# A change to a kernel

A Trainium2 kernel in raw Bass. Each change is traced through the code before it is run; then its result is given, and at the end why.

## The inputs

From the reference program:

~~~python
D_MODEL = 1024
BATCH = 1
SEQ = 512
DEPTH = 1
DEC_BATCH = 8
DEC_SEQ = 4
PAST_LEN = 512
PAGE_SIZE = 128
MIX_WIDTH = D_MODEL
HG_HEADS = 4
HG_DIM = (MIX_WIDTH // 2) // HG_HEADS
HG_WIDTH = HG_HEADS * HG_DIM
HG_CHUNK = 32
MB_HEADS = 8
MB_DIM = (MIX_WIDTH - HG_WIDTH) // MB_HEADS
MB_WIDTH = MB_HEADS * MB_DIM
MB_BLOCK = 256
MB_TOPK = 3
MB_QBLK = 64
IN_WIDTHS = (HG_WIDTH, HG_WIDTH, HG_WIDTH, HG_WIDTH, MB_WIDTH, MB_WIDTH, MB_WIDTH)
IN_PROJ = sum(IN_WIDTHS)
MEM_LEN = 256
XA_HEADS = 4
XA_DIM = D_MODEL // XA_HEADS
N_GROUPS = 4
EXP_PER_GROUP = 8
N_EXPERTS = N_GROUPS * EXP_PER_GROUP
EXP_TOPK = 2
D_EXPERT = D_MODEL
MOE_BLK = 128
RMS_EPS = 1e-6
kernel_name = 'hymba_hgrn2_moba_hmoe_step'
~~~

The reference program's inputs, by name, type and shape:

~~~text
x_prompt: float32 [1, 512, 1024]
x_sample: float32 [8, 4, 1024]
state_hgrn: float32 [1, 8, 4, 128, 128]
cache_moba_k: float32 [1, 40, 128, 8, 64]
cache_moba_v: float32 [1, 40, 128, 8, 64]
cache_mem_k: float32 [1, 8, 256, 4, 256]
cache_mem_v: float32 [1, 8, 256, 4, 256]
page_table: int32 [8, 4]
mem_prompt: float32 [1, 256, 1024]
g_mix: float32 [1, 1024]
w_in: float32 [1, 1024, 3584]
hg_lb: float32 [2, 512]
hg_norm: float32 [1, 128]
w_out: float32 [1, 1024, 1024]
g_cross: float32 [1, 1024]
g_mem: float32 [1, 1024]
w_xq: float32 [1, 1024, 1024]
w_xk: float32 [1, 1024, 1024]
w_xv: float32 [1, 1024, 1024]
w_xo: float32 [1, 1024, 1024]
g_ffn: float32 [1, 1024]
w_grp: float32 [1, 1024, 4]
b_grp: float32 [1, 4]
w_exp: float32 [1, 1024, 32]
b_exp: float32 [1, 32]
w1: float32 [1, 32, 1024, 1024]
w3: float32 [1, 32, 1024, 1024]
w2: float32 [1, 32, 1024, 1024]
g_final: float32 [1024]
~~~

## The kernel

This version passes the check below. Parts that the changes do not touch are left out, as marked.

~~~python
from contextlib import ExitStack
import numpy as np
import concourse.bass as bass
from concourse import mybir
F32 = mybir.dt.float32
U32 = mybir.dt.uint32
I32 = mybir.dt.int32
ACT = mybir.ActivationFunctionType
ALU = mybir.AluOpType
AX = mybir.AxisListType.X
P = 128
D = 1024
KC = D // P
SEQ = 512
NT = SEQ // P
NB, NQ = 8, 4
NS = NB * NQ
TOK = SEQ + NS
TILES = [(i, P) for i in range(NT)] + [(NT, NS)]
HG, HD = 4, 128
# ... lines 21 to 26 left out
MT = MEM // P
# ... lines 28 to 33 left out
EPS = 1e-6
# ... lines 35 to 75 left out
OUTS = [("y_prompt", (1, SEQ, D)), ("y_sample", (NB, NQ, D)), ("hg_prompt", (1, 1, HG, HD, HD)),
        ("mk_prompt", (1, 1, SEQ, MB, MD)), ("mv_prompt", (1, 1, SEQ, MB, MD)),
        ("xk_prompt", (1, 1, MEM, XH, XD)), ("xv_prompt", (1, 1, MEM, XH, XD)),
        ("hg_sample", (1, NB, HG, HD, HD)), ("mk_sample", (1, NB, NQ, MB, MD)),
# ... lines 80 to 88 left out
def plan_jobs():
# ... lines 90 to 107 left out
    add("A", "hf", "rows")
    all_of("A", "hf")
    add("A", "hq", "rows")
    all_of("V", "hq")
    add("A", "mq", "rows")
# ... lines 113 to 187 left out
    for half in range(2):
        add("A", "xq", half, "rows")
# ... lines 190 to 235 left out
    def wait_emptied(self, eng, *name):
        who = self.jobs[self.number[name]][1]
        eng.wait_ge(self.emptied[who], self.rank[name] + 1)
# ... lines 239 to 246 left out
class Steps:
    def __init__(self, sem):
        self.sem, self.n = sem, 0
    def did(self, ins):
        ins.then_inc(self.sem, 1)
        self.n += 1
        return self.n
    def settle(self, eng):
        eng.wait_ge(self.sem, self.n)
def step_kernel(nc, a):
    with ExitStack() as ctx:
        def sb(name, shape, dt=F32):
            return ctx.enter_context(nc.sbuf_tensor(name, shape, dt))
        def sem(name):
            return ctx.enter_context(nc.semaphore(name))
        ring = sb("ring", [P, 12, 2, D])
        r_x = sb("r_x", [P, 5 * D])
# ... lines 264 to 266 left out
        gain = sb("gain", [P, D])
        ident = sb("ident", [P, P])
        maskd = sb("maskd", [P, SEQ])
        masko = sb("masko", [P, 3 * P])
        masks = sb("masks", [NS, HG * NS])
        bsel = sb("bsel", [NS, NB])
        scan = sb("scan", [P, TOK])
        alibi = sb("alibi", [P, 2 * SEQ - P])
        sbias = sb("sbias", [P, PAST + 2 * NS])
        mvs = sb("mvs", [NS, 512])
        srows = sb("srows", [P, P])
        before = sb("before", [P, P])
        ones = sb("ones", [P, P])
        iota = sb("iota", [P, P])
        tokid = sb("tokid", [P, 5])
        steps = sb("steps", [P, 8])
        lbl = sb("lbl", [P, 2, HG])
        lb = sb("lb", [P, HG])
        omlb = sb("omlb", [P, HG])
        ghn = sb("ghn", [P, HD])
        ss = sb("ss", [P, 22])
        y0 = sb("y0", [P, 22])
        nt = sb("nt", [P, 4, 22])
        hss = sb("hss", [P, 5, HG])
        hy0 = sb("hy0", [P, 5, HG])
        hnt = nt[:, :, 0:5 * HG].rearrange("p k (i h) -> p k i h", h=HG)
        dl = sb("dl", [P, HG, NCH + NB])
        stat = sb("stat", [P, 4, 2 * NT])
        table = sb("table", [P, NBLK // 2], U32)
        sidx = maskd[:, 0:NE].bitcast(U32)
        store = maskd[:, NE:3 * NE]
        stmp = maskd[:, 3 * NE:4 * NE]
        zeros = sb("zeros", [P, P])
        yidx = sb("yidx", [P, 2, 5], U32)
        ovi = sb("ovi", [1, 1 + XBLK], I32)
        gates = sb("gates", [P, 2, 5])
        psum_t = ctx.enter_context(nc.psum_tensor("psum", [P, 8, 512], F32))
        psum = [psum_t[:, n, :] for n in range(8)]
        tok_rows = nc.dram_tensor("tok_rows", [TOK, D], F32, kind="Internal").ap()
        out_rows = nc.dram_tensor("out_rows", [NBLK * CAP, D], F32, kind="Internal").ap()
        def part(buf, at, *shape):
            n = int(np.prod(shape))
            v = buf[:, at:at + n]
            if len(shape) == 1:
                return v
            names = "abcd"[:len(shape)]
            kw = {c: s for c, s in zip(names[1:], shape[1:])}
            return v.rearrange(f"p ({' '.join(names)}) -> p {' '.join(names)}", **kw)
        flat = ring[:, :, :, :].rearrange("p a b n -> p (a b n)")
        W0, KV, TAIL = 0, 8192, 16384
        wslot = [part(flat, W0 + 4096 * n, KC, 512) for n in range(2)]
        xr = part(r_x, 0, 5, D)
        hT = part(r_h, 0, KC, TOK)
        mixT = part(r_mix, 0, KC, TOK)
        hn = [part(r_c, D * n, D) for n in range(2)]
# ... lines 322 to 342 left out
        state = part(r_x, 2048, 6, HG, HD)
        kdn = part(r_h, 0, NT, HG, HD)
        osq = part(r_mix, 0, 512)
        s0 = part(r_h, 0, NB, HG, HD)
# ... lines 347 to 358 left out
        memx = part(r_c, 4 * TOK, MT, D)
        memT = part(flat, TAIL, KC, MEM)
        memk = part(flat, TAIL + 2048, MT, D)
        memv = part(flat, TAIL + 4096, MT, D)
# ... lines 363 to 367 left out
        xkbuf = [part(flat, TAIL + 2048 * n, MT, D) for n in range(3)]
        xvbuf = [part(flat, KV + 2048 * n, MT, D) for n in range(4)]
# ... lines 370 to 376 left out
        for name, n in (("lg", 5 * 36), ("g8", 40), ("m8", 40), ("i8f", 5), ("ohg", 20), ("ge", 20), ("gw", 5),
                        ("pr", 5 * 32), ("se", 40), ("me", 40), ("ek", 10), ("ex", 5), ("eid", 10),
                        ("m", 2 * 5 * 32), ("ms", 5 * 32), ("cnt", 32), ("big", 32 * 8), ("ovn", 32),
                        ("ove", 32), ("ovs", 32), ("tmp", 2 * 5 * 32), ("rk", 10), ("qk", 10), ("rr", 10),
                        ("ovk", 10), ("sk", 10), ("t1", 10), ("t2", 10), ("ohs", 2 * 5 * NBLK),
                        ("ohr", 2 * 5 * CAP), ("cmp", XBLK * 32), ("exs", XBLK), ("bias", 36), ("wr", KC * 36)):
# ... lines 383 to 385 left out
        i8 = sb("i8", [P, 5, 8], U32)
        xg = part(r_c, 0, D)
        xT = part(r_c, 2048, KC, P)
        he = [part(r_c, 3072 + 512 * n, 512) for n in range(2)]
        h2 = [part(r_c, 4096 + 512 * n, 512) for n in range(2)]
        heT = [part(r_c, 5120 + 512 * n, 4, P) for n in range(2)]
        ys = [part(r_c, 6144 + 512 * n, 512) for n in range(2)]
        yg = [[part(b, at, D) for b, at in pair] for pair in
              (((r_c, 0), (r_c, D)), ((r_c, 2 * D), (r_c, 3 * D)), ((r_c, 4 * D), (r_c, 5 * D)),
               ((r_c, 6 * D), (r_c, 7 * D)), ((r_h, 0), (r_h, D)))]
        J = Banks(nc, psum, sem)
        x_in = [sem(f"x{i}_in") for i in range(5)]
        gain0_in, gain_in = sem("gain0_in"), sem("gain_in")
        const_in = sem("const_in")
        ident_in = sem("ident_in")
        w_in = [sem(f"wslot{n}_in") for n in range(2)]
        mem_in = sem("mem_in")
        s0_in = sem("s0_in")
        k_in = [sem(f"k{n}_in") for n in range(3)]
        v_in = sem("v_in")
        xk_in = [sem(f"xk{n}_in") for n in range(3)]
        xv_in = sem("xv_in")
        xr_in = sem("xr_in")
        rtw_in = sem("router_weights_in")
        rooted = sem("rooted")
        normed = sem("normed")
        exped = sem("exped")
        hgd, hga = sem("hg_exponents"), sem("hg_exps")
        zeroed = sem("zeroed")
        head_ready = sem("head_ready")
        o_gated, o_root, heads_done = sem("o_gated"), sem("o_root"), sem("heads_done")
        qkx_done = sem("qx_and_kdx_done")
        s_max, s_exp, s_share, s_prob = sem("s_max"), sem("s_exp"), sem("s_share"), sem("s_prob")
        qx_done = sem("qx_done")
        sc_full, sc_free = sem("sample_scores_full"), sem("sample_scores_free")
        ss_max, ss_exp, ss_prob = sem("ss_max"), sem("ss_exp"), sem("ss_prob")
        xs_max, xs_exp, xs_prob = sem("xs_max"), sem("xs_exp"), sem("xs_prob")
        xr_new = sem("xr_new")
        r_exp_in, r_exp = sem("router_exp_in"), sem("router_exp")
        onehots, routed = sem("onehots"), sem("routed")
        stored_ids = sem("store_indices")
        out_mk, out_mv, out_s, out_mem, out_s0 = (sem(f"out_{n}") for n in ("mk", "mv", "s", "mem", "s0"))
        rows_out = [sem(f"rows{n}_out") for n in range(2)]
        zeros_out = sem("zeros_out")
        a_step, v_step, p_step = sem("act_step"), sem("dve_step"), sem("pool_step")
        wm_in = [sem(f"moe_w{r}_in") for r in range(12)]
        wm_odd_in = [sem(f"moe_odd_w{r}_in") for r in range(4)]
        up_used, down_used = sem("moe_up_weights_used"), sem("moe_down_weights_used")
        xg_in = sem("xg_in")
        xt_full, xt_free = sem("xt_full"), sem("xt_free")
        up_exp, up_free = sem("up_exp"), sem("up_free")
        ht_full, ht_free = sem("ht_full"), sem("ht_free")
        y_free = sem("y_free")
        dve_moe = sem("dve_moe_steps")
        rows_in = [sem(f"out_rows{n}_in") for n in range(2)]
        late_in = [sem(f"late_rows{n}_in") for n in range(2)]
        moe_done, late_stored = sem("moe_done"), sem("late_stored")
        yg_in = [sem(f"yg{n}_in") for n in range(5)]
# ... lines 444 to 454 left out
        def rows(i):
            return P if i < NT else NS
        def tok(i):
            return slice(P * i, P * i + rows(i))
# ... lines 459 to 467 left out
        def moe_place(r, u):
            if u == 0 or r >= 4:
                return ring[:, r, :, :]
            return part(r_h if r < 2 else r_mix, 2 * D * (r % 2), 2, D)
# ... lines 472 to 478 left out
        def load_pages(eng, pages, dst, pool_name, b, s):
            for j in range(NPG):
                src = a[pool_name][0][bass.ds(pages[b][j], 1)].rearrange("a r h d -> (a r) (h d)")
                eng.dma_start(dst[:, j, :], src).then_inc(s, 16)
        @block.sync
        def _(sp):
            for i in range(NT):
                sp.dma_start(xr[:, i, :], x_rows[:, i, :]).then_inc(x_in[i], 16)
                if i == 0:
                    sp.dma_start(gain[:, :], a["g_mix"].to_broadcast([P, D])).then_inc(gain0_in, 16)
            sp.dma_start(xr[0:NS, NT, :], x_samp).then_inc(x_in[NT], 16)
            def weights(tag):
# ... lines 491 to 494 left out
                src = a[name][0].rearrange("(k p) n -> p k n", p=P)[:, :, 512 * col:512 * (col + 1)]
                sp.dma_start(wslot[n % 2], src).then_inc(w_in[n % 2], 16)
# ... lines 497 to 579 left out
            for i, r in TILES:
                sp.wait_ge(normed, 18 + i)
                sp.dma_start(y_rows[:, i, :] if i < NT else y_samp, yg[i][0][0:r, :]).then_inc(fin_out, 16)
            sp.wait_ge(fin_out, 80)
        @block.gpsimd
        def _(pool):
# ... lines 586 to 591 left out
            pool.dma_start(lbl[:, :, :], a["hg_lb"].rearrange("l (h k) -> k l h", k=HD),
                           allow_slow_non_contiguous=True).then_inc(const_in, 16)
            pool.dma_start(ghn[:, :], a["hg_norm"].to_broadcast([P, HD])).then_inc(const_in, 16)
            pool.memset(zeros[:, :], 0.0).then_inc(p_step, 1)
            pool.wait_ge(p_step, 1)
            n = XBLK * CAP * D // P // P
# ... lines 598 to 607 left out
            pool.dma_start(memx, a["mem_prompt"].rearrange("b (i p) d -> p (b i) d", p=P)).then_inc(mem_in, 16)
            J.wait_filled(pool, "U", NCH - 1)
            pool.dma_start(s0, a["state_hgrn"][0].rearrange("b h k v -> k b h v")).then_inc(s0_in, 16)
            pool.dma_start(gain[:, :], a["g_mem"].to_broadcast([P, D])).then_inc(gain_in, 16)
# ... lines 612 to 614 left out
            pool.dma_start(gain[:, :], a["g_cross"].to_broadcast([P, D])).then_inc(gain_in, 16)
            J.wait_filled(pool, "KT", NB - 1, 3)
            pool.dma_start(xr[:, 0:NT, :], x_rows).then_inc(xr_in, 16)
            pool.dma_start(xr[0:NS, NT, :], x_samp).then_inc(xr_in, 16)
            J.wait_filled(pool, "mem", 3, 1)
            pool.wait_ge(out_mem, 32)
            for b in range(NB):
                if b == 2:
                    pool.wait_ge(normed, 12)
                    pool.dma_start(gain[:, :], a["g_ffn"].to_broadcast([P, D])).then_inc(gain_in, 16)
# ... lines 625 to 633 left out
            pool.dma_start(rt["bias"][:, 0:NG], a["b_grp"].to_broadcast([P, NG])).then_inc(rtw_in, 16)
            pool.dma_start(rt["bias"][:, NG:36], a["b_exp"].to_broadcast([P, NE])).then_inc(rtw_in, 16)
            pool.dma_start(store, a["c_store"]).then_inc(rtw_in, 16)
            pool.wait_ge(normed, 17)
            pool.dma_start(gain[:, :], a["g_final"].to_broadcast([P, D])).then_inc(gain_in, 16)
# ... lines 639 to 650 left out
                    pool.wait_ge(zeros_out, 48)
                    pool.wait_ge(stored_ids, 1)
                pool.indirect_dma_start(half_rows, bass.IndirectOffsetOnAxis(ap=sidx[:, e:e + 1], axis=0), ys[e % 2], None,
                                        bounds_check=2 * NE * CAP - 1, oob_is_err=False).then_inc(rows_in[e % 2], 16)
            gather(0)
            gather(1)
            for e in range(NE):
                if e % 2 == 0 and 2 <= e // 2 + 1 < NE // 2:
                    gather(e // 2 + 1)
                store_rows(e)
            n_ov = pool.value_load(ovi[0:1, 0:1], min_val=0, max_val=XBLK)
            for c in range(NE // 2, NBLK // 2):
                with pool.If(n_ov > 2 * c - NE):
                    gather(c)
            pool.wait_ge(moe_done, 1)
            for n in range(2):
                pool.wait_ge(rows_in[n], 16 * NE // 2)
            for i, r in TILES:
                for k in range(2):
                    pool.indirect_dma_start(yg[i][k][0:r, :], None, out_rows,
                                            bass.IndirectOffsetOnAxis(ap=yidx[0:r, k, i:i + 1], axis=0))\
                        .then_inc(yg_in[i], 16)
        @block.scalar
        def _(act):
            st = Steps(a_step)
            def rstd_root(n, src, width, out_junk):
# ... lines 677 to 683 stand in the diff
                rstd_root(n, src, D, hn[n % 2][0:r, :])
            def evac(out, *name, view=None):
                J.wait_filled(act, *name)
                src = J.bank(*name)
                J.empties(act.activation(out, view(src) if view else src, ACT.Copy), *name)
            def sample_rows(*what):
                evac(srows[:, :], *what, "rows", view=lambda s: s[:, 0:P])
            def turned(what, i):
                evac(hT[:, 0:4, tok(i)], what, i, 0,
                     view=lambda s: s.rearrange("p (k t) -> p k t", k=4)[:, :, 0:rows(i)])
            def rows_evac(dst, what, i):
                if i < NT:
                    evac(dst, what, i)
                    return
                J.wait_filled(act, what, i)
                for n in range(4):
                    ins = act.activation(dst[0:NS, P * n:P * (n + 1)], J.bank(what, i)[NS * n:NS * (n + 1), 0:P], ACT.Copy)
                J.empties(ins, what, i)
            for i, r in TILES:
                act.wait_ge(x_in[i], 16)
                if i >= 2:
                    J.wait_filled(act, "hT", i - 2, 1)
                norm_root(i, xr[0:r, i, :])
                if i:
                    turned("hT", i - 1)
                if i >= 2:
                    rows_evac(mkn[:, i - 2, :], "mk", i - 2)
            turned("hT", NT)
            for i in (NT - 1, NT):
                rows_evac(mkn[:, i, :], "mk", i)
            J.wait_emptied(act, "mk", NT)
            act.dma_start(a["mk_prompt"][0, 0].rearrange("(i p) h d -> p i (h d)", p=P), mkn[:, 0:NT, :]).then_inc(out_mk, 16)
            act.dma_start(a["mk_sample"][0].rearrange("b t h d -> (b t) (h d)"), mkn[0:NS, NT, :]).then_inc(out_mk, 16)
            sample_rows("hf")
            for c in range(5):
                J.wait_filled(act, "hf", c)
                s = J.bank("hf", c)
                if c < 4:
                    J.empties(act.activation(fk[:, c, 0:SEQ], s, ACT.Exp, scale=-1.0), "hf", c)
                else:
                    J.empties(act.activation(fk[:, :, SEQ:TOK], s[:, 0:128].rearrange("p (c t) -> p c t", c=4),
                                             ACT.Exp, scale=-1.0), "hf", c)
            sample_rows("hq")
            for c in range(5):
                J.wait_filled(act, "hq", c)
                if c >= 2:
                    J.wait_emptied(act, "hq", c - 2)
                n = SEQ if c < 4 else 128
                act.activation(qtmp[c % 2][:, 0:n], J.bank("hq", c)[:, 0:n], ACT.Exp, scale=-1.0).then_inc(exped, 1)
# ... lines 733 to 737 left out
            def head_exps(h):
# ... lines 739 to 742 left out
                act.activation(hgt["bc"], hgt["ta"], ACT.Exp, scale=-1.0).then_inc(hga, 1)
# ... lines 744 to 752 left out
            for c in range(5):
                J.wait_filled(act, "mq", c)
                s = J.bank("mq", c)
                if c < 4:
                    ins = act.activation(mqT[:, c, 0:SEQ], s, ACT.Copy, scale=MD ** -0.5)
                else:
                    ins = act.activation(mqT[:, :, SEQ:TOK], s[:, 0:128].rearrange("p (c t) -> p c t", c=4),
                                         ACT.Copy, scale=MD ** -0.5)
# ... lines 761 to 779 left out
            for i, r in TILES:
                J.wait_filled(act, "hg", i)
                if i < NT:
                    ins = act.activation(gh[:, i, :], J.bank("hg", i), ACT.Exp, scale=-1.0)
                else:
                    for n in range(4):
                        ins = act.activation(gh[0:NS, i, P * n:P * (n + 1)], J.bank("hg", i)[NS * n:NS * (n + 1), 0:P],
                                             ACT.Exp, scale=-1.0)
# ... lines 788 to 800 left out
            for h in range(HG):
                evac(kds[0:NS, HD * h:HD * (h + 1)], "kds", h, view=lambda s: s[0:NS, 0:HD])
            def head_squares(i):
                r = rows(i)
                J.wait_filled(act, "o", i)
                act.wait_ge(o_gated, i + 1)
                src = J.bank("o", i)
                for h in range(HG):
                    ins = act.activation(osq[0:r, HD * h:HD * (h + 1)], src[0:r, HD * h:HD * (h + 1)],
                                         ACT.Square, accum_out=hss[0:r, i, h:h + 1])
                    if h < HG - 1:
                        st.did(ins)
                J.empties(ins, "o", i)
            def turn_heads(i):
                evac(mixT[:, 0:HG, tok(i)], "hgT", i,
                     view=lambda s: s.rearrange("p (h t) -> p h t", h=HG)[:, :, 0:rows(i)])
            def probs(n):
# ... lines 818 to 820 left out
                act.activation(p, p, ACT.Copy, scale=stat[:, 3, n % 8:n % 8 + 1]).then_inc(s_prob, 1)
            def moba_step(h):
# ... lines 823 to 826 left out
                if h < MB:
                    for i in range(NT):
                        n = NT * h + i
                        act.wait_ge(s_max, n + 1)
                        p = pb[h % 2][i][:, 0:P * (i + 1)]
                        act.activation(p, p, ACT.Exp, bias=stat[:, 1, n % 8:n % 8 + 1],
                                       accum_out=stat[:, 2, n % 8:n % 8 + 1]).then_inc(s_exp, 1)
                        if h and i < NT // 2:
                            turned_probs(2 * i)
                            turned_probs(2 * i + 1)
                        if i:
                            probs(n - 1)
                    probs(n)
                if h:
                    if h == MB:
                        for k in range(NT):
                            turned_probs(k)
                    if h % 2 == 0:
                        evac(mixT[:, 4 + h // 2 - 1, 0:SEQ], "OT", h // 2 - 1)
            act.wait_ge(out_mk, 32)
            J.wait_emptied(act, "hq", 4)
            for i in range(NT):
                moba_step(2 * i)
                head_squares(i)
                moba_step(2 * i + 1)
            J.wait_emptied(act, "U", NCH - 1)
            act.dma_start(a["hg_prompt"][0, 0].rearrange("h k v -> k h v"), state[:, NCH % 6, :, :]).then_inc(out_s, 16)
            moba_step(MB)
            for i0, i1, r in ((0, NT, P), (NT, NT + 1, NS)):
# ... lines 856 to 862 stand in the diff
            for i in range(MT):
                norm_root(5 + i, memx[:, i, :])
            for i, _ in TILES:
                turn_heads(i)
            for i in range(MT):
                evac(memT[:, 0:4, P * i:P * (i + 1)], "memT", i, 0, view=lambda s: s.rearrange("p (k t) -> p k t", k=4))
            act.wait_ge(out_mv, 32)
            for n in range(4):
                dst = (memk, memv)[n // 2]
                evac(dst[:, 0, 512 * (n % 2):512 * (n % 2 + 1)], "mem", n, 0)
                if n == 1:
                    for c in (0, 2):
                        evac(memkT[:, 2 * c:2 * c + 2, :], "memKT", c, view=lambda s: s.rearrange("p (k t) -> p k t", k=2))
                if n % 2:
                    J.wait_emptied(act, "mem", n, 0)
                    J.wait_emptied(act, "mem", n, 1)
                    out = a[("xk_prompt", "xv_prompt")[n // 2]][0, 0].rearrange("(i p) h d -> p i (h d)", p=P)
                    act.dma_start(out, dst).then_inc(out_mem, 16)
            def keys_turned(b):
                if b >= 2:
                    act.wait_ge(sc_full, b // 2)
                else:
                    act.wait_ge(out_s0, 16)
                for c in (0, 2):
                    evac(kT[b % 2][:, c, :], "KT", b, c)
            def sample_exps(g):
                act.wait_ge(ss_max, g + 1)
                act.activation(sx, sx, ACT.Exp, bias=stat[:, 1, 0:1], accum_out=stat[:, 2, 0:1]).then_inc(ss_exp, 1)
            def sample_probs(g):
                if g:
                    J.wait_filled(act, "Os", g - 1)
                evac(ptS, "Pt", g, view=lambda s: s.rearrange("p (j n) -> p j n", j=NPG))
            def sample_out(g):
                if g:
                    J.wait_filled(act, "OsT", g - 1)
                evac(osb, "Os", g)
            for b in range(4):
                keys_turned(b)
            sample_exps(0)
            keys_turned(4)
            keys_turned(5)
            sample_probs(0)
            sample_out(0)
            keys_turned(6)
            keys_turned(7)
            sample_exps(1)
            sample_probs(1)
            sample_out(1)
            for n, i in enumerate(LAST_HALF):
                if n >= 2:
                    turned("h2T", LAST_HALF[n - 2])
                    J.wait_filled(act, "h2T", LAST_HALF[n - 2], 1)
                J.wait_emptied(act, "x1", 1, i)
                norm_root(7 + n, xr[0:rows(i), i, :])
            for i in LAST_HALF[3:]:
                turned("h2T", i)
            def scaled_q(half, c):
                J.wait_filled(act, "xq", half, c)
                s = J.bank("xq", half, c)
                if c < 4:
                    ins = act.activation(qT[:, 4 * half + c, 0:SEQ], s, ACT.Copy, scale=XD ** -0.5)
                else:
                    ins = act.activation(qT[:, 4 * half:4 * half + 4, SEQ:TOK],
                                         s[:, 0:128].rearrange("p (c t) -> p c t", c=4), ACT.Copy, scale=XD ** -0.5)
                J.empties(ins, "xq", half, c)
            for half in range(2):
                sample_rows("xq", half)
                for c in (0, 2, 4):
                    scaled_q(half, c)
            act.wait_ge(out_mem, 32)
            for h in range(XH + 1):
                if h < XH:
                    for i2 in range(2):
                        act.wait_ge(xs_max, 2 * h + i2 + 1)
                        s = J.bank("XS", h, i2)
                        for u in range(2):
                            n = (2 * i2 + u) + 4 * (h % 2)
                            ins = act.activation(xp[h % 2][:, 2 * i2 + u, :], s[:, MEM * u:MEM * (u + 1)], ACT.Exp,
                                                 bias=stat[:, 1, n:n + 1], accum_out=stat[:, 2, n:n + 1])
                            if u == 0:
                                st.did(ins)
# ... lines 944 to 952 left out
            def mem_exps(g):
                act.wait_ge(xs_max, 2 * XH + g + 1)
                act.activation(xsx, psum[6][:, 0:MEM], ACT.Exp, bias=stat[:, 1, 0:1], accum_out=stat[:, 2, 0:1])\
# ... lines 956 to 963 left out
                evac(xosb[:, 0, :], "XOs", g, 0)
            for b in range(4):
                mem_keys_turned(b)
            mem_exps(0)
            mem_keys_turned(4)
            mem_probs(0)
            mem_out(0)
            mem_keys_turned(5)
            mem_keys_turned(6)
            mem_keys_turned(7)
            mem_exps(1)
            mem_probs(1)
            mem_out(1)
            def stored_and_turned(n):
                i = LAST_HALF[n]
                act.wait_ge(normed, 13 + n)
                act.dma_start(tok_rows[P * i:P * i + rows(i), :], hn[n % 2][0:rows(i), :]).then_inc(rows_out[n % 2], 16)
                turned("h3T", i)
            for n, i in enumerate(LAST_HALF):
                if n >= 2:
                    stored_and_turned(n - 2)
                    J.wait_filled(act, "h3T", LAST_HALF[n - 2], 1)
                    act.wait_ge(rows_out[n % 2], 16 * (n // 2))
                J.wait_emptied(act, "x2", 1, i)
                norm_root(12 + n, xr[0:rows(i), i, :])
            for n in range(3, 5):
                stored_and_turned(n)
            act.wait_ge(r_exp_in, 1)
            act.activation(rt["ge"], rt["ge"], ACT.Exp).then_inc(r_exp, 1)
            act.wait_ge(r_exp_in, 2)
            act.activation(rt["ex"], rt["ex"], ACT.Exp).then_inc(r_exp, 1)
            def rows_turned(j):
                act.wait_ge(xt_full, j + 1)
                act.activation(xT[:, 4:8, :], psum[1].rearrange("p (k t) -> p k t", k=4), ACT.Copy).then_inc(xt_free, 1)
            def gate_exp(j, c):
                u = c % 2
                act.wait_ge(up_used, 16 * j + 8 * (c + 1))
                if reused(j, c):
                    act.wait_ge(up_free, 2 * j + (c - 1))
                act.activation(he[u], psum[2 + 2 * u], ACT.Exp, scale=-1.0).then_inc(up_exp, 1)
            def down(j, c, late=False):
                u = c % 2
                act.wait_ge(ht_full, 2 * j + (c + 1))
                act.activation(heT[u].rearrange("p c t -> p (c t)"), psum[6], ACT.Copy).then_inc(ht_free, 1)
                act.wait_ge(down_used, 8 * j + 4 * (c + 1))
                if not late:
                    if reused(j, c):
                        act.wait_ge(rows_in[u], 16 * (j if c >= 0 else j - 1))
                    act.activation(ys[u], psum[7], ACT.Copy).then_inc(y_free, 1)
# ... lines 1013 to 1026 left out
            gate_exp(0, 0)
            gate_exp(0, 1)
            rows_turned(1)
            down(0, 0)
            pair(1)
            with act.Fori(2, NE // 2 - 1) as j:
                pair(j)
            gate_exp(NE // 2 - 1, 0)
            down(NE // 2 - 1, -1)
            gate_exp(NE // 2 - 1, 1)
            down(NE // 2 - 1, 0)
            down(NE // 2 - 1, 1)
            act.wait_ge(zeros_out, 48)
            n_ov = act.value_load(ovi[0:1, 0:1], min_val=0, max_val=XBLK)
            with act.If(n_ov > 0):
                with act.Fori(NE // 2, NBLK // 2) as j:
                    with act.If(2 * j - NE < n_ov):
                        rows_turned(j)
                        for u in range(2):
                            gate_exp(j, u)
                            down(j, u, late=True)
                        for u in range(2):
# ... lines 1049 to 1055 stand in the diff
            act.wait_ge(out_mk, 32)
            act.wait_ge(out_mv, 32)
            act.wait_ge(out_s, 16)
            act.wait_ge(out_mem, 32)
            act.wait_ge(out_s0, 16)
        @block.vector
        def _(dve):
            st = Steps(v_step)
            def v(ins):
                st.did(ins)
                st.settle(dve)
            def evac(out, *name, view=None):
                J.wait_filled(dve, *name)
# ... lines 1069 to 1080 stand in the diff
                dve.wait_ge(rooted, n + 1)
                y = refined(y0[0:r, n:n + 1], ss[0:r, n:n + 1], D, [nt[0:r, k, n:n + 1] for k in range(3)], 1)
                dve.scalar_tensor_tensor(out=out, in0=src, scalar=y, in1=gain[0:r, :], op0=ALU.mult, op1=ALU.mult)\
                    .then_inc(normed, 1)
            def turned(what, i):
                evac(hT[:, 4:8, tok(i)], what, i, 1,
                     view=lambda s: s.rearrange("p (k t) -> p k t", k=4)[:, :, 0:rows(i)])
            dve.wait_ge(gain0_in, 16)
            for i, r in TILES:
                norm_scale(i, xr[0:r, i, :], hn[i % 2][0:r, :])
                if i:
                    turned("hT", i - 1)
            turned("hT", NT)
            dve.wait_ge(const_in, NCONST)
            dve.tensor_tensor(lb[:, :], lbl[:, 1, :], lbl[:, 0, :], ALU.subtract).then_inc(hgd, 1)
            for c in range(5):
                dve.wait_ge(exped, c + 1)
                n = SEQ if c < 4 else 128
                t = qtmp[c % 2][:, 0:n]
                v(dve.tensor_scalar(t, t, 1.0, None, ALU.add))
                v(dve.reciprocal(t, t))
                s = J.bank("hq", c)
                if c < 4:
                    ins = dve.tensor_tensor(qh[:, c, 0:SEQ], s, t, ALU.mult)
                else:
                    ins = dve.tensor_tensor(qh[:, :, SEQ:TOK], s[:, 0:n].rearrange("p (c t) -> p c t", c=4),
                                            t.rearrange("p (c t) -> p c t", c=4), ALU.mult)
# ... lines 1108 to 1110 left out
            v(dve.reciprocal(lb[:, :], lb[:, :]))
# ... lines 1112 to 1117 left out
            def gate_share(h):
                v(dve.tensor_scalar(fk[:, h, :], fk[:, h, :], 1.0, None, ALU.add))
                v(dve.reciprocal(fk[:, h, :], fk[:, h, :]))
            def decayed(h):
# ... lines 1122 to 1124 left out
                st.did(dve.tensor_scalar(f, f, -1.0, 1.0, ALU.mult, ALU.add))
                st.did(dve.tensor_scalar(t["tb"], t["lf"], -21.0, None, ALU.max))
# ... lines 1127 to 1129 left out
                st.did(dve.tensor_tensor(cut(t["ta"], SUB, 0, SEQ), b8,
                                         b8[:, :, 3:4].to_broadcast([P, SEQ // SUB, SUB]), ALU.subtract))
                b4 = cut(t["bc"], NQ, SEQ, TOK)
                st.did(dve.tensor_tensor(cut(t["ta"], NQ, SEQ, TOK), b4,
# ... lines 1134 to 1136 left out
                for j in range(3):
                    st.did(dve.tensor_tensor(qo[:, j], bj[:, j + 1],
                                             bj[:, j, :, SUB - 1:SUB].to_broadcast([P, NCH, SUB]), ALU.subtract))
                b32 = cut(t["b"], CH, 0, SEQ)
                for j in range(3):
                    n = SUB * (j + 1)
                    st.did(dve.tensor_tensor(kb[j].rearrange("p (c t) -> p c t", t=CH)[:, :, 0:n],
                                             b32[:, :, n - 1:n].to_broadcast([P, NCH, n]), b32[:, :, 0:n], ALU.subtract))
                st.did(dve.tensor_tensor(cut(t["dec"], CH, 0, SEQ), b32[:, :, CH - 1:CH].to_broadcast([P, NCH, CH]),
# ... lines 1146 to 1153 left out
                st.did(dve.tensor_tensor(t["qd"], q, t["tb"], ALU.mult))
                st.did(dve.tensor_tensor(t["kd"], k, t["bc"], ALU.mult))
                q3 = q[:, 0:SEQ].rearrange("p (c j u) -> p j c u", j=CH // SUB, u=SUB)
                k32 = cut(k, CH, 0, SEQ)
                for j in range(3):
                    st.did(dve.tensor_tensor(qo[:, j], qo[:, j], q3[:, j + 1], ALU.mult))
                    kv = kb[j].rearrange("p (c t) -> p c t", t=CH)[:, :, 0:SUB * (j + 1)]
                    st.did(dve.tensor_tensor(kv, kv, k32[:, :, 0:SUB * (j + 1)], ALU.mult))
                st.settle(dve)
                st.did(dve.tensor_tensor(k, t["dec"], k, ALU.mult))
                dve.tensor_tensor(q, q, t["lf"], ALU.mult).then_inc(head_ready, 1)
            def weights_inside(h):
# ... lines 1166 to 1171 left out
                for j in range(3):
                    st.did(dve.copy_predicated(a4[:, j + 1], masko[:, P * j:P * (j + 1)].bitcast(U32)
# ... lines 1174 to 1177 left out
            def gated(i):
                r = rows(i)
# ... lines 1180 to 1182 left out
                v(dve.reciprocal(g, g))
# ... lines 1184 to 1192 left out
                st.did(dve.tensor_tensor(g3, g3, ghn[0:r, :].unsqueeze(1).to_broadcast([r, HG, HD]), ALU.mult))
# ... lines 1194 to 1202 left out
                weights_inside(h)
                if h == 2:
                    gated(4)
            def new_state(n):
                J.wait_filled(dve, "U", n)
                if n >= 5:
                    J.wait_filled(dve, "o", (n - 5) // 4)
                if n:
                    J.wait_emptied(dve, "U", n - 1)
                for h in range(HG):
                    u = J.bank("U", n)[:, HD * h:HD * (h + 1)]
                    dst = state[:, (n + 1) % 6, h, :]
                    if n == 0:
                        ins = dve.tensor_copy(dst, u)
                    else:
                        ins = dve.scalar_tensor_tensor(out=dst, in0=state[:, n % 6, h, :], scalar=dl[:, h, n:n + 1],
                                                       in1=u, op0=ALU.mult, op1=ALU.add)
                J.empties(ins, "U", n)
            def gate_applied(i):
                r = rows(i)
                J.wait_filled(dve, "o", i)
                g = gh[0:r, i, :]
                dve.tensor_tensor(g, J.bank("o", i)[0:r, :], g, ALU.mult).then_inc(o_gated, 1)
            def heads_normed(i0, i1, r):
                dve.wait_ge(o_root, 1 if i0 == 0 else 2)
                y = refined(hy0[0:r, i0:i1, :], hss[0:r, i0:i1, :], HD, [hnt[0:r, k, i0:i1, :] for k in range(3)], HG)
                for i in range(i0, i1):
                    g = gh[0:r, i, :].rearrange("p (h v) -> p h v", h=HG)
                    dve.tensor_tensor(g, g, y[:, i - i0, :].unsqueeze(2).to_broadcast([r, HG, HD]), ALU.mult)\
                        .then_inc(heads_done, 1)
            def softmax_stats(src, col, sem_max, n=1):
                dve.tensor_reduce(stat[:, 1, col:col + n], src, AX, ALU.max, negate=True).then_inc(sem_max, 1)
            def probs(p, col, sem_exp, count, sem_prob):
                dve.wait_ge(sem_exp, count)
                v(dve.reciprocal(stat[:, 3, col:col + 1], stat[:, 2, col:col + 1]))
                dve.tensor_scalar(p, p, stat[:, 3, col:col + 1], None, ALU.mult).then_inc(sem_prob, 1)
            def share(n):
                dve.wait_ge(s_exp, n + 1)
                dve.reciprocal(stat[:, 3, n % 8:n % 8 + 1], stat[:, 2, n % 8:n % 8 + 1]).then_inc(s_share, 1)
            def moba_step(h):
                for i in range(NT):
                    n = NT * h + i
                    m = P * (i + 1)
                    J.wait_filled(dve, "S", h, i)
                    if h >= 2:
                        J.wait_filled(dve, "PT", h - 2, NT - 1)
                    p = pb[h % 2][i][:, 0:m]
                    J.empties(dve.scalar_tensor_tensor(out=p, in0=alibi[:, SEQ - P - P * i:SEQ - P - P * i + m],
                                                       scalar=2.0 ** -(h + 1), in1=J.bank("S", h, i)[:, 0:m],
                                                       op0=ALU.mult, op1=ALU.add), "S", h, i)
# ... lines 1253 to 1279 left out
            for b in range(NB):
                J.wait_filled(dve, "Us", b)
                for h in range(HG):
                    u = J.bank("Us", b)[:, HD * h:HD * (h + 1)]
# ... lines 1284 to 1288 left out
            for i in range(MT):
                norm_scale(5 + i, memx[:, i, :], hn[(5 + i) % 2])
# ... lines 1291 to 1347 left out
            def add_rows(tag, half, i):
                J.wait_filled(dve, tag, half, i)
                x = xr[0:rows(i), i, 512 * half:512 * (half + 1)]
# ... lines 1351 to 1357 left out
            def summed(what, turn, n0, meanwhile, logit=None):
                def norm(n):
                    i = LAST_HALF[n]
                    norm_scale(n0 + n, xr[0:rows(i), i, :], hn[(n0 + n) % 2][0:rows(i), :])
# ... lines 1362 to 1389 left out
            for h in range(XH + 1):
# ... lines 1391 to 1403 left out
                if h < XH:
                    for i2 in range(2):
                        J.wait_emptied(dve, "XS", h, i2)
                        for u in range(2):
                            n = 2 * i2 + u + 4 * (h % 2)
                            v(dve.reciprocal(stat[:, 3, n:n + 1], stat[:, 2, n:n + 1]))
# ... lines 1410 to 1455 left out
            def logit(n):
# ... lines 1457 to 1460 left out
                r = rows(i)
                J.wait_filled(dve, "logit", i)
                J.empties(dve.tensor_tensor(lg[0:r, i, :], rt["bias"][0:r, :], J.bank("logit", i)[0:r, 0:36], ALU.add),
# ... lines 1464 to 1466 left out
            R = rt
# ... lines 1468 to 1520 left out
            v(dve.reciprocal(R["gw"], R["gw"]))
            v(dve.tensor_scalar(R["t1"][:, 0:5], R["ex"], 1.0, None, ALU.add))
            v(dve.reciprocal(R["t1"][:, 0:5], R["t1"][:, 0:5]))
# ... lines 1524 to 1528 left out
            tmp = R["tmp"].rearrange("p (k i n) -> p k i n", k=2, i=5)
            rk = R["rk"].rearrange("p (k i) -> p k i", k=2)
            J.empties(dve.tensor_tensor(tmp, m, s[:, 0:160].rearrange("p (i n) -> p i n", i=5).unsqueeze(1)
                                        .to_broadcast([P, 2, 5, NE]), ALU.mult), "rank")
            J.wait_emptied(dve, "rank")
            v(dve.tensor_reduce(rk, tmp, AX, ALU.add))
# ... lines 1535 to 1546 left out
            tmp = R["tmp"].rearrange("p (a n) -> p a n", a=10)
            v(dve.tensor_tensor(tmp, R["m"].rearrange("p (a n) -> p a n", a=10),
                                R["ovs"].unsqueeze(1).to_broadcast([P, 10, NE]), ALU.mult))
            v(dve.tensor_reduce(R["ovk"], tmp, AX, ALU.add))
# ... lines 1551 to 1581 left out
            def gated_product(j, c):
# ... lines 1583 to 1587 left out
                dve.reciprocal(he[u], he[u]).then_inc(dve_moe, 1)
# ... lines 1589 to 1612 left out
            def expert_rows_added(i):
                r = rows(i)
                dve.wait_ge(yg_in[i], 32)
                x = xr[0:r, i, :]
                v(dve.scalar_tensor_tensor(out=x, in0=yg[i][0][0:r, :], scalar=gates[0:r, 0, i:i + 1], in1=x,
                                           op0=ALU.mult, op1=ALU.add))
                dve.scalar_tensor_tensor(out=x, in0=yg[i][1][0:r, :], scalar=gates[0:r, 1, i:i + 1], in1=x,
                                         op0=ALU.mult, op1=ALU.add).then_inc(xr_new, 1)
            expert_rows_added(0)
            for i, r in TILES:
                if i < NT:
                    expert_rows_added(i + 1)
                norm_scale(17 + i, xr[0:r, i, :], yg[i][0][0:r, :])
        @block.tensor
        def _(pe):
            def turn(what, i, n, ready):
                r = rows(i)
                pe.wait_ge(normed, ready)
                for half in range(2):
                    J.wait_free(pe, what, i, half)
                    s = J.bank(what, i, half)
                    for k in range(4):
                        ins = pe.transpose(s[:, P * k:P * k + r], hn[n % 2][0:r, P * (4 * half + k):P * (4 * half + k + 1)],
# ... lines 1636 to 1647 left out
            def features_out(what, *key, chunks=range(5)):
                w = weights(what if not key else f"xq{key[0]}")
                for c in chunks:
                    if c == 0:
                        J.wait_free(pe, what, *key, "rows")
                        J.fills(quarters(J.bank(what, *key, "rows"), NT, w, hT), what, *key, "rows")
# ... lines 1654 to 1658 left out
                    else:
                        J.wait_emptied(pe, what, *key, "rows")
# ... lines 1661 to 1734 left out
            def turn_heads(i):
                r = rows(i)
                pe.wait_ge(heads_done, i + 1)
                J.wait_free(pe, "hgT", i)
                for h in range(HG):
                    ins = pe.transpose(J.bank("hgT", i)[:, P * h:P * h + r], gh[0:r, i, HD * h:HD * (h + 1)], ident[0:r, 0:r])
# ... lines 1741 to 1772 left out
            for i in range(NT):
                for c in range(P // CH):
# ... lines 1775 to 1777 left out
                    for h in range(HG):
                        ins = pe.matmul(J.bank("U", n)[:, HD * h:HD * (h + 1)], kdn[q, i, h, :], vh[q, i, HD * h:HD * (h + 1)],
# ... lines 1780 to 1784 left out
                for h in range(HG):
                    c0 = slice(HD * h, HD * (h + 1))
# ... lines 1787 to 1800 left out
            for h in range(HG):
                c0 = slice(HD * h, HD * (h + 1))
# ... lines 1803 to 1807 left out
            for b in range(NB):
                J.wait_free(pe, "Us", b)
                for h in range(HG):
                    c0 = slice(HD * h, HD * (h + 1))
# ... lines 1812 to 2026 left out
            def logit(n):
# ... lines 2028 to 2033 left out
                for k in range(KC):
                    ins = pe.matmul(J.bank("logit", i)[0:rows(i), 0:36], hT[:, k, tok(i)], wr[:, k, :], start=(k == 0), stop=(k == KC - 1))
# ... lines 2036 to 2061 left out
            def paired(src, k):
                pair = src[:, 2 * P * (k // 2):2 * P * (k // 2 + 1)]
# ... lines 2064 to 2140 left out
def kernel(**inputs):
# ... lines 2142 to 2145 left out
    arrays["g_final"] = arrays["g_final"].reshape(1, D)
# ... lines 2147 to 2154 left out
~~~

## The check

Each version is built for the chip and then run in the instruction-level simulator with its race detector on. The run must end, and the outputs must be finite and agree with the reference within bounds. A version can fail by a data race, a semaphore race, a deadlock, NaN or inf, wrong values, a read of memory that it has not written, or a refusal by the build. The simulator fills memory that was never written with NaN and refuses most reads of bytes that still belong to an earlier tile.

## Change 1, to the kernel above

~~~diff
--- before.py
+++ after.py
@@ -677,7 +677,7 @@
                 r = src.shape[0]
                 st.did(act.activation(out_junk, src, ACT.Square, accum_out=ss[0:r, n:n + 1]))
                 st.settle(act)
-                act.activation(y0[0:r, n:n + 1], ss[0:r, n:n + 1], ACT.Sqrt, scale=1.0 / width, bias=EPS)\
+                act.activation(y0[0:r, n:n + 1], ss[0:r, n:n + 1], ACT.Abs_reciprocal_sqrt, scale=1.0 / width, bias=EPS)\
                     .then_inc(rooted, 1)
             def norm_root(n, src):
                 r = src.shape[0]
@@ -856,7 +856,7 @@
                 if i0 == NT:
                     head_squares(NT)
                 J.wait_emptied(act, "o", i1 - 1)
-                act.activation(hy0[0:r, i0:i1, :], hss[0:r, i0:i1, :], ACT.Sqrt, scale=1.0 / HD, bias=EPS)\
+                act.activation(hy0[0:r, i0:i1, :], hss[0:r, i0:i1, :], ACT.Abs_reciprocal_sqrt, scale=1.0 / HD, bias=EPS)\
                     .then_inc(o_root, 1)
             act.wait_ge(mem_in, 16)
             act.wait_ge(qkx_done, 1)
@@ -1049,7 +1049,7 @@
                             act.wait_ge(late_in[u], 32 * j - 32 * (NE // 2 - 1))
                         act.activation(nt[0:1, 3, bass.ds(j - NE // 2, 1)], ss[0:1, 0:1], ACT.Copy).then_inc(late_stored, 1)
             act.activation(nt[0:1, 3, 21:22], ss[0:1, 0:1], ACT.Copy).then_inc(moe_done, 1)
-            act.activation(nt[0:1, 3, 20:21], ss[0:1, 0:1], ACT.Sqrt)
+            act.activation(nt[0:1, 3, 20:21], ss[0:1, 0:1], ACT.Abs_reciprocal_sqrt)
             for i, r in TILES:
                 act.wait_ge(xr_new, i + 1)
                 rstd_root(17 + i, xr[0:r, i, :], D, yg[i][0][0:r, :])
@@ -1069,12 +1069,9 @@
                 src = J.bank(*name)
                 J.empties(dve.tensor_copy(out, view(src) if view else src), *name)
             def refined(root, mean_src, width, tmp, cols):
-                v(dve.reciprocal(root, root))
-                v(dve.tensor_scalar(tmp[0], mean_src, 1.0 / width, EPS, ALU.mult, ALU.add))
-                v(dve.tensor_tensor(tmp[1], tmp[0], root, ALU.mult))
-                v(dve.tensor_tensor(tmp[1], tmp[1], root, ALU.mult))
-                v(dve.tensor_scalar(tmp[1], tmp[1], -0.5, 1.5, ALU.mult, ALU.add))
-                v(dve.tensor_tensor(tmp[2], tmp[1], root, ALU.mult))
+                v(dve.scalar_tensor_tensor(out=tmp[0], in0=mean_src, scalar=width * EPS, in1=root, op0=ALU.add, op1=ALU.mult))
+                v(dve.scalar_tensor_tensor(out=tmp[1], in0=tmp[0], scalar=-0.5 / width, in1=root, op0=ALU.mult, op1=ALU.mult))
+                v(dve.scalar_tensor_tensor(out=tmp[2], in0=tmp[1], scalar=1.5, in1=root, op0=ALU.add, op1=ALU.mult))
                 return tmp[2]
             def norm_scale(n, src, out):
                 r = src.shape[0]
~~~

### Trace

1. The diff, in order.
   - `rstd_root`: the function that writes `y0[0:r, n:n + 1]` becomes `Abs_reciprocal_sqrt`. Scale, bias and `.then_inc(rooted, 1)` stay.
   - The head loop: the function that writes `hy0[0:r, i0:i1, :]` changes the same way. `.then_inc(o_root, 1)` stays.
   - After `moe_done`: the unsignalled activation into `nt[0:1, 3, 20:21]` changes function.
   - `refined`: six VectorE instructions become three. The in-place reciprocal of `root` goes, `tmp[0]`, `tmp[1]` and `tmp[2]` are each written once, and the argument `cols` stays unused.
   - No semaphore, PSUM bank, allocation or shape changes.

2. Does every root now match what `refined` expects? Formerly ScalarE gave sqrt(m), with m = ss/width + EPS, and `v(dve.reciprocal(root, root))` inverted it. Now ScalarE gives 1/sqrt(|m|) and nothing inverts it. The printed callers of `refined` are `norm_scale`, with `y0` from `rstd_root`, and `heads_normed`, with `hy0` from the head loop. Both producers change in the same diff. `rstd_root` serves n = 0..16 through `norm_root` and n = 17..21 through the final loop's direct call, so all 22 columns of `y0` change together. No printed producer still leaves a square root, so the meanings agree.

3. Is the new algebra the same Newton step? Let s = `mean_src`, w = `width`, r = `root`.
   - First: `op0=ALU.add`, `op1=ALU.mult` gives (s + w·EPS)·r, which is w·m·r.
   - Second: multiplying by `-0.5 / width` and then by r gives -0.5·m·r².
   - Third: adding 1.5 and multiplying by r gives (1.5 - 0.5·m·r²)·r.
   
   For w = 1024 the added constant is 0.001024, and for the heads, w = 128, it is 0.000128. Both equal w times 1e-6, so epsilon is scaled correctly. As a numerical trial, m = 4 and r = 0.5 give w·2, then -0.5, then 0.5, which is 1/2. With r = 0.505 the second result is -0.51005 and the third about 0.49992. A relative error of 1 percent therefore falls to about 0.015 percent, and the sign is right.

4. Can the activation yield NaN or inf? Its input is scale·ss + EPS with a non-negative sum of squares, so it is at least 1e-6 and the root is at most 1000. The third site has no epsilon: it reads `ss[0:1, 0:1]`, the sum of squares of the first prompt row, written at n = 0 by `accum_out=ss[0:r, n:n + 1]`. With a drawn, non-zero row this is positive. Its destination is plane 3, column 20 of `nt`, while `norm_scale` passes `[nt[0:r, k, n:n + 1] for k in range(3)]`, planes 0 to 2. The result enters no printed computation; the site appears to bring in the table before the final roots.

5. Is the function acceptable? The Trainium skill's ScalarE page warns that `Rsqrt` and `Reciprocal` are enum members with known accuracy issues. This is a third name, and the page does not state its accuracy or enum membership. A modest approximation error is reduced by the Newton step of step 3. Whether the builder accepts this member is not settled by the printed lines and remains a residual doubt. The same page's limit of eight table sets is not visibly approached: the printed functions are Exp, Square, Copy and this one. A table load is placed before an activation that needs one, so the Exp calls between roots cost time rather than correctness.

6. Does removing the reciprocal remove an ordering? `norm_scale` still has `dve.wait_ge(rooted, n + 1)` before `refined`, so the first trip waits for 1, n = 7 waits for 8, and n = 21 waits for 22. The heads wait on `o_root` at 1 and then 2. These waits precede the first read of `root`, which is now in the first fused instruction. `y0` columns differ for each n, and `hy0` is split into rows i = 0..3 and then i = 4. VectorE no longer writes either buffer, so there is one hazard fewer.

7. Are the dependent steps in `refined` ordered? The skill says a same-engine read after write is not safe without a semaphore. Each new instruction is wrapped in `v`, which performs `st.did(ins)` and `st.settle(dve)`. If the counter stands at 100, the waits are for 101, 102 and 103. `tmp[0]` has landed before the second instruction, `tmp[1]` before the third, and `tmp[2]` before `dve.scalar_tensor_tensor(out=out, ... scalar=y ...)`. The count is computed by `Steps`; no printed wait holds a literal that depended on six steps.

8. Can the shorter chain overwrite a y still in use? `hnt` views columns 0..19 of `nt`, so the heads' y occupies columns 0..15 of plane 2, and norms 5 and 6 write columns 5 and 6 of the same plane after `heads_normed`. Could the third instruction reach plane 2 before the last `heads_done` multiply has read it? Two new instructions come first, on planes 0 and 1. The PSUM page says the VectorE queue is strict FIFO, and the VectorE page says the next op does not start until the pipe empties except where not held. More firmly, norm 5 first waits for `rooted`, and the third instruction waits through `v` on its two predecessors, which follow the multiplies in the queue. In the other direction, with columns 0..4 read as scalars by early norms, many settled VectorE instructions lie between. The overwrite does not materialise.

9. Are the operands legal? For norms, `in0`, `in1` and `out` are [r, 1] SBUF fp32. For heads they are [r, 4, 4] and then [32, 1, 4], and `hss`, `hy0` and `hnt` have the same shape after slicing. All start at partition 0, so the warning about two SBUF inputs in different quadrants does not apply. An immediate scalar already appears in this instruction as `scalar=2.0 ** -(h + 1)`. No operand of the norms exceeds its 22 columns.

10. Is `mean_src` complete at the read? In `rstd_root`, `st.settle(act)` lies between Square and the root, so `rooted` covers `ss`. For heads, `J.wait_emptied(act, "o", i1 - 1)` follows the last Square before the root, and `o_root` then releases VectorE.

11. Forecast: no fault was found on any schedule. The riskiest new access is the first fused read of `root` and `mean_src`, closed by `dve.wait_ge(rooted, n + 1)` for the norms and the `o_root` wait for the heads. The values follow the same Newton step from matching producers. The remaining doubt is the build's or simulator's treatment of the new activation function, so a pass is expected.

Verdict before the run: it passes the check (chance of passing: 89 in 100).

### Result

The version passed the check. It also gave the right result on a Trainium2 chip.

## Why change 1 passed

A near version produced NaN or inf:

~~~text
NonfiniteError: dt.float32@psum_set+1024:[[4096, 128], [1, 512]]_acted has 87 nonfinite elements, 0.13275146484375%
~~~

From that version to this one (the hunks that bear on the fault; 7 others are left out):

~~~diff
--- before.py
+++ after.py
@@ -673,10 +674,13 @@
         def _(act):
             st = Steps(a_step)
-            def mean_square(n, src, width, out_junk):
+            def rstd_root(n, src, width, out_junk):
                 r = src.shape[0]
-                act.activation(out_junk, src, ACT.Square, scale=width ** -0.5, accum_out=ss[0:r, n:n + 1]).then_inc(squared, 1)
-            def norm_square(n, src):
+                st.did(act.activation(out_junk, src, ACT.Square, accum_out=ss[0:r, n:n + 1]))
+                st.settle(act)
+                act.activation(y0[0:r, n:n + 1], ss[0:r, n:n + 1], ACT.Abs_reciprocal_sqrt, scale=1.0 / width, bias=EPS)\
+                    .then_inc(rooted, 1)
+            def norm_root(n, src):
                 r = src.shape[0]
-                mean_square(n, src, D, hn[n % 2][0:r, :])
+                rstd_root(n, src, D, hn[n % 2][0:r, :])
             def evac(out, *name, view=None):
                 J.wait_filled(act, *name)
@@ -849,9 +853,14 @@
             act.dma_start(a["hg_prompt"][0, 0].rearrange("h k v -> k h v"), state[:, NCH % 6, :, :]).then_inc(out_s, 16)
             moba_step(MB)
-            head_squares(NT)
+            for i0, i1, r in ((0, NT, P), (NT, NT + 1, NS)):
+                if i0 == NT:
+                    head_squares(NT)
+                J.wait_emptied(act, "o", i1 - 1)
+                act.activation(hy0[0:r, i0:i1, :], hss[0:r, i0:i1, :], ACT.Abs_reciprocal_sqrt, scale=1.0 / HD, bias=EPS)\
+                    .then_inc(o_root, 1)
             act.wait_ge(mem_in, 16)
             act.wait_ge(qkx_done, 1)
             for i in range(MT):
-                norm_square(5 + i, memx[:, i, :])
+                norm_root(5 + i, memx[:, i, :])
             for i, _ in TILES:
                 turn_heads(i)
@@ -1059,11 +1069,13 @@
                 src = J.bank(*name)
                 J.empties(dve.tensor_copy(out, view(src) if view else src), *name)
-            def inverse_root(rstd, mean):
-                v(dve.tensor_scalar(rstd, mean, EPS, -0.5, ALU.add, ALU.mult))
-                return rstd
+            def refined(root, mean_src, width, tmp, cols):
+                v(dve.scalar_tensor_tensor(out=tmp[0], in0=mean_src, scalar=width * EPS, in1=root, op0=ALU.add, op1=ALU.mult))
+                v(dve.scalar_tensor_tensor(out=tmp[1], in0=tmp[0], scalar=-0.5 / width, in1=root, op0=ALU.mult, op1=ALU.mult))
+                v(dve.scalar_tensor_tensor(out=tmp[2], in0=tmp[1], scalar=1.5, in1=root, op0=ALU.add, op1=ALU.mult))
+                return tmp[2]
             def norm_scale(n, src, out):
                 r = src.shape[0]
-                dve.wait_ge(squared, n + 1)
-                y = inverse_root(y0[0:r, n:n + 1], ss[0:r, n:n + 1])
+                dve.wait_ge(rooted, n + 1)
+                y = refined(y0[0:r, n:n + 1], ss[0:r, n:n + 1], D, [nt[0:r, k, n:n + 1] for k in range(3)], 1)
                 dve.scalar_tensor_tensor(out=out, in0=src, scalar=y, in1=gain[0:r, :], op0=ALU.mult, op1=ALU.mult)\
                     .then_inc(normed, 1)
@@ -1210,7 +1222,6 @@
                 dve.tensor_tensor(g, J.bank("o", i)[0:r, :], g, ALU.mult).then_inc(o_gated, 1)
             def heads_normed(i0, i1, r):
-                J.wait_emptied(dve, "o", i1 - 1)
-                v(dve.tensor_scalar(hss[0:r, i0:i1, :], hss[0:r, i0:i1, :], 1.0 / HD, None, ALU.mult))
-                y = inverse_root(hy0[0:r, i0:i1, :], hss[0:r, i0:i1, :])
+                dve.wait_ge(o_root, 1 if i0 == 0 else 2)
+                y = refined(hy0[0:r, i0:i1, :], hss[0:r, i0:i1, :], HD, [hnt[0:r, k, i0:i1, :] for k in range(3)], HG)
                 for i in range(i0, i1):
                     g = gh[0:r, i, :].rearrange("p (h v) -> p h v", h=HG)
~~~

The rule is in the code. ScalarE must deliver 1/sqrt(m), and `refined` must compute (1.5 - 0.5·m·r²)·r from it. The change could break most easily if only one side changed. `refined` no longer runs `dve.reciprocal(root, root)`, so both producers, into `y0` and `hy0`, must use `ACT.Abs_reciprocal_sqrt`, and both do. `scalar=width * EPS` and `scalar=-0.5 / width` then give -0.5·m·r², and the third instruction adds 1.5 and multiplies by r. `dve.wait_ge(rooted, n + 1)` and the `o_root` wait order the reads.

The near version has no root at all. Its `inverse_root` is `v(dve.tensor_scalar(rstd, mean, EPS, -0.5, ALU.add, ALU.mult))`, which yields -0.5·(m + EPS). That is negative and grows with the mean square, so the norms amplify large rows instead of levelling them. The values stay finite at first, then most likely overflow in an `ACT.Exp` with `scale=-1.0` over PSUM.

The message reports 87 nonfinite elements in a 128 by 512 activation result at offset 1024. With partition step 4096, that offset is bank 2 in fp32 elements. `gate_exp` with u = 0 reads `psum[2]` and fits likely. The message does not name the instruction, and other jobs may use that bank.

The trace in hindsight. The forecast was right. Steps 2 and 3 decided it: producers and consumer change together, and the three instructions equal the former Newton step. The trial recounts: 4·0.505² is 1.0201, giving -0.51005 and then 0.49992.

Step 8 is false in "the heads' y occupies columns 0..15 of plane 2". Those are the first call's columns only. The second call, i = 4, uses 16..19, so the span is 0..19. Its conclusion does not change. The order it gives for `heads_normed` and norm 5 rests on left-out VectorE lines. Step 5 misplaces the limit of eight table sets: the ScalarE page speaks of eight backing slots that are refilled when there are more sets, and the limit stands on the page about the activation tables. Its conclusion does not change either.

The result settles step 5's doubt: the build accepts `Abs_reciprocal_sqrt` and its accuracy suffices, on the chip too.

To carry over. When a normalisation moves its reciprocal into the activation, check that every producer of the root delivers the inverse root and evaluate the refinement once with numbers, sign and epsilon scaling included.
